# Modulated transformer trunk with FFNs, retention, and attention over latents and context

A Trainium2 kernel in Tile, and a series of changes to it. Each change is traced through the code, then its result is given.

The kernel runs in two passes: `write_down` records every allocation and engine call in a `Plan`, and `plan.issue()` then issues them by priced readiness once their recorded dependencies are counted down. Tokens are handled as three chunks, 512 and 512 latent and 256 context, and `gemm_fm` and `gemm_tm` accumulate three products per step in PSUM from F32R high and low parts. ScalarE applies activations and copies, VectorE does norms, reductions and recurrences, GpSimd takes some elementwise multiplies, and the sync queue moves data. Projections pass through DRAM scratch such as `dsc`, `bsc` and `csc` to the retention and attention stages. Tiles share slots by tag (`ms` has two, `m2` three, the PSUM tags `g` and `t` four each), and tracked accesses order readers, writers and slot reuse.

## The inputs

The reference program's inputs, by name, type and shape:

~~~text
x_prompt: float32 [1, 256, 1024]
x_sample: float32 [1, 1024, 1024]
cache_b_k: float32 [1, 1, 256, 2, 64]
cache_b_v: float32 [1, 1, 256, 2, 64]
cache_c_k: float32 [1, 1, 256, 4, 64]
cache_c_v: float32 [1, 1, 256, 4, 64]
state_lru: float32 [1, 1, 2, 256]
state_ret: float32 [1, 1, 2, 4, 64, 64]
c: float32 [1, 1024]
c_ctx: float32 [1024]
w_mod: float32 [1, 1024, 9216]
b_mod: float32 [1, 9216]
norm_g: float32 [1, 3, 1024]
ffn_w_in: float32 [1, 2, 1024, 5632]
ffn_w_out: float32 [1, 2, 2816, 1024]
w_in: float32 [1, 1024, 2816]
w_out: float32 [1, 1024, 1024]
conv_w: float32 [1, 4, 256]
conv_b: float32 [1, 256]
lru_w_r: float32 [1, 2, 4, 64, 64]
lru_b_r: float32 [1, 2, 256]
lru_w_i: float32 [1, 2, 4, 64, 64]
lru_b_i: float32 [1, 2, 256]
lru_lambda: float32 [1, 2, 256]
gqa_qn: float32 [1, 64]
gqa_kn: float32 [1, 64]
nat_qn: float32 [1, 64]
nat_kn: float32 [1, 64]
nat_bias: float32 [1, 4, 15, 31]
ret_decay: float32 [1, 2, 4]
ret_gn: float32 [1, 256]
~~~

## The kernel

This version passes the check below. Parts that the changes do not touch are left out, as marked.

~~~python
import heapq
import numpy as np
import concourse.bass as bass
import concourse.tile as tile
from concourse import mybir
F32 = mybir.dt.float32
F32R = mybir.dt.float32r
AF = mybir.ActivationFunctionType
ALU = mybir.AluOpType
AX = mybir.AxisListType
PSUM = bass.MemoryType.PSUM
DRAM = bass.MemoryType.DRAM
P = 128
D = 1024
KT = 8
NLAT = 1024
NCTX = 256
T = NLAT + NCTX
FF = 2816
NFF = FF // P
EPS = 1e-6
CHUNKS = [(0, 512), (512, 512), (1024, 256)]
CO = NLAT + 3
KR0 = [0, 0, 0, 2, 4, 6, 8, 8]
SM_FIELDS = [
# ... lines 26 to 28 left out
SM = {}
# ... lines 30 to 33 left out
NSM = _o
def tok_chunk(t):
    return (t // 4, (t % 4) * P)
ROW = 1 << 24
TABLE = {AF.Silu: 1, AF.Sqrt: 2, AF.Exp: 3, AF.Sigmoid: 4, AF.Gelu_apprx_tanh: 5}
class View:
    __slots__ = ("tile", "off", "dims", "chain", "dtype")
    def __init__(self, tile_, off, dims, chain, dtype):
        self.tile, self.off, self.dims, self.chain, self.dtype = tile_, off, dims, chain, dtype
    @property
    def shape(self):
        return [n for n, _ in self.dims]
    def _with(self, off, dims, *step):
        return View(self.tile, off, dims, self.chain + (step,), self.dtype)
    def __getitem__(self, key):
# ... lines 49 to 69 left out
    def rearrange(self, pattern, **sizes):
        left, right = (self._groups(s) for s in pattern.split("->"))
        at = {}
        for (n, st), g in zip(self.dims, left):
            known = 1
            for a in g:
                known *= sizes.get(a, 1)
            ns = [sizes.get(a, n // known) for a in g]
            for a, m in zip(reversed(g), reversed(ns)):
                at[a] = (m, st)
                st *= m
        dims = []
        for g in right:
            n, st = 1, 0
            for a in reversed(g):
                m, s = at[a]
                assert n == 1 or m == 1 or s == n * st, pattern
                st = s if n == 1 else st
                n *= m
            dims.append((n, st))
        return self._with(self.off, dims, "rearrange", pattern, sizes)
    @staticmethod
    def _groups(s):
# ... lines 93 to 103 left out
        return out
    def to_broadcast(self, shape):
        dims = [(m, 0 if n == 1 else st) for (n, st), m in zip(self.dims, shape)]
        return self._with(self.off, dims, "to_broadcast", shape)
    def bitcast(self, dt):
        v = self._with(self.off, self.dims, "bitcast", dt)
        v.dtype = dt
        return v
# ... lines 112 to 139 left out
    def __init__(self, kind, arg, seq):
        self.kind, self.arg, self.seq = kind, arg, seq
        self.eng = self.call = None
        self.cost = self.ready = self.end = 0.0
        self.deps, self.outs, self.nin, self.table = set(), [], 0, 0
class VTile:
    def __init__(self, pool, shape, dt, name, tag, bufs):
        self.pool, self.shape, self.dt, self.name, self.tag, self.bufs = pool, shape, dt, name, tag, bufs
        self.rows = pool.kw.get("space") != DRAM
        self.hist, self.users, self.left, self.last, self.real = [], [], 0, 0.0, None
        self.stop = {}
class VPool:
    def __init__(self, plan, kw):
        self.plan, self.kw, self.users, self.real, self.cm = plan, kw, [], None, None
    def tile(self, shape, dt, name, tag=None, bufs=None):
        t = VTile(self, list(shape), dt, name, tag or name, bufs or self.kw.get("bufs", 1))
        node = self.plan.node("alloc", t)
        node.deps.add(self.open)
        t.alloc = node
        dims, st = [], 1
        for n in reversed(shape[1:]):
            dims.insert(0, (n, st))
            st *= n
        return View(t, 0, [(shape[0], ROW if t.rows else st)] + dims, (), dt)
class Engine:
    def __init__(self, plan, name, real):
        self.plan, self.name, self.real = plan, name, real
    def __getattr__(self, meth):
        return lambda *a, **k: self.plan.record(self.name, self.real, meth, a, k)
class Plan:
    def __init__(self, tc):
        nc = tc.nc
        self.after = None
        self.tc, self.nodes, self.offset, self.mem, self.log = tc, [], 0, None, []
        self.V, self.S, self.G, self.TE, self.Q = (
            Engine(self, n, e) for n, e in (("V", nc.vector), ("S", nc.scalar), ("G", nc.gpsimd),
                                            ("T", nc.tensor), ("Q", nc.sync)))
    def node(self, kind, arg):
        n = Node(kind, arg, len(self.nodes) + self.offset)
        n.order = len(self.nodes)
        self.nodes.append(n)
        return n
    def pool(self, **kw):
        p = VPool(self, kw)
        p.open = self.node("open", p)
        if self.mem is not None:
            p.open.deps.add(self.mem)
        self.mem = p.open
        return p
    def close(self, p):
        n = self.node("close", p)
        n.deps.update(p.users)
        n.deps.add(self.mem)
        self.mem = n
    def record(self, eng, real, meth, a, k):
        n = self.node("op", None)
        n.eng, n.call = eng, (real, meth, a, k)
# ... lines 197 to 235 left out
    def issue(self):
# ... lines 237 to 259 left out
        def done(n, end):
            n.end = end
            for o in n.outs:
                lat = LAT_SAME.get(n.eng, 0.0) if n.eng == o.eng else LAT if n.eng and o.eng else 0.0
                o.ready = max(o.ready, end + lat)
                o.nin -= 1
                if o.nin == 0:
                    arrive(o)
        def arrive(n):
# ... lines 269 to 277 left out
            elif n.kind == "open":
                p = n.arg
                p.cm = self.tc.tile_pool(**p.kw)
# ... lines 281 to 287 left out
        def give(key):
            tg = tags[key]
            while tg["free"] and tg["wait"] and tg["wait"][0][0] == nxt[key][0]:
# ... lines 291 to 296 left out
                t.real = t.pool.real.tile(t.shape, t.dt, name=t.name, **kw)
# ... lines 298 to 305 left out
        while todo[0] < total:
# ... lines 307 to 332 left out
            cost = n.cost
            if e == "S" and n.table not in (0, table[0]):
                cost += 1.28
                table[0] = n.table
            real, meth, a, k = n.call
            f = lambda v: v.real() if isinstance(v, View) else v
            getattr(real, meth)(*[f(v) for v in a], **{q: f(v) for q, v in k.items()})
            todo[0] += 1
# ... lines 341 to 353 left out
                    tags[key]["free"].append(t.last)
                    t.real = None
                    give(key)
        for p in reversed(opened):
            p.cm.__exit__(None, None, None)
        self.time = max(free.values())
LAT = 0.4
LAT_SAME = {"V": 0.12, "S": 0.1, "G": 0.1}
SWITCH = 300
def price(eng, meth, a, k):
    def size(v):
        n = 1
        for m in v.shape[1:]:
            n *= m
        return n
    def psum(*vs):
        return any(isinstance(v, View) and v.tile.pool.kw.get("space") == PSUM for v in vs)
    if eng == "Q":
        n = 4
        for m in a[0].shape:
            n *= m
        return n / 360e3
    if eng == "T":
        full = a[1].dtype == F32
        if meth == "transpose":
            return 0.107 if full else 0.056
        n = size(a[2])
        if full:
            if a[0].off >= ROW and size(a[1]) < 128:
                return 0.1
            return max(4 * n / 2400, 0.213) + 0.002
        return (n if n >= 256 else 4 * n) / 2400 + 0.0025
    n = max(size(v) for v in a[:2] if hasattr(v, "shape"))
    if eng == "S":
        return 0.1 + n * 0.00084 + (0.09 if meth == "activation" and "bias" in k else 0.0)
    if eng == "G":
        return 0.13 + n * (0.0034 if meth in ("tensor_copy", "tensor_scalar") else 0.0021)
    base = 0.128 if psum(*a[:3]) else 0.068
    if meth in ("memset", "tensor_copy", "tensor_scalar") and not psum(*a[:2]):
        return base + n * 0.00053
    if meth == "reciprocal":
        return base + n * 0.0066
    return base + n * 0.00104
def trunk_kernel(tc: tile.TileContext, I: dict, O: dict):
    plan = Plan(tc)
    write_down(plan, I, O)
    with tc.manual_schedule():
        plan.issue()
    return plan
def write_down(plan, I, O):
# ... lines 404 to 414 left out
    def T5(dt=F32, name="t5t"):
        return t5.tile([P, W5], dt, name=name, tag="t5")
    def M2(dt=F32, name="m2t"):
        return m2.tile([P, 512], dt, name=name, tag="m2", bufs=3)
    def MS(dt=F32, name="mst"):
        return m2.tile([P, 512], dt, name=name, tag="ms", bufs=2)
    ident = cp.tile([P, P], F32, name="ident")
    ones = cp.tile([P, P], F32, name="ones")
    small = cp.tile([P, NSM], F32, name="small")
    eps = cp.tile([P, 1], F32, name="eps")
    cs32 = cp.tile([P, KT, 32], F32, name="cs32")
    modT = cp.tile([P, 9, KT, 2], F32, name="modT")
    scl = cp.tile([P, 3, KT, 2], F32, name="scl")
    def smv(name, i=0, n=1):
        o, w = SM[name]
        return small[:, o + i:o + i + n]
    def load_split(src, n=1024):
        raw = wp.tile([P, 1024], F32, name="raw", tag="raw", bufs=2)
        hi = wp.tile([P, 1024], F32R, name="whi", tag="whi", bufs=4)
        lo = wp.tile([P, 1024], F32R, name="wlo", tag="wlo", bufs=4)
        dma(raw[:, :n], src)
        S.copy(hi[:, :n], raw[:, :n])
        V.tensor_tensor(lo[:, :n], raw[:, :n], hi[:, :n].bitcast(F32), ALU.subtract)
        return hi, lo
    def split(hi, lo, src):
        S.copy(hi, src)
        V.tensor_tensor(lo, src, hi.bitcast(F32), ALU.subtract)
# ... lines 442 to 457 left out
    def PG(name="pg"):
        return pG.tile([P, 512], F32, name=name, tag="g", bufs=4)
    def PT_(dt=F32, name="ptb"):
        return pT.tile([P, 512], dt, name=name, tag="t", bufs=4)
    def mod_finish(s):
        if s % 3 == 1:
            n = s // 3
            V.scalar_tensor_tensor(
                scl[:, n].rearrange("p k v -> p (k v)"), modT[:, s].rearrange("p k v -> p (k v)"), 1.0,
                scl[:, n].rearrange("p k v -> p (k v)"), ALU.add, ALU.mult)
        if s in (2, 8):
            V.tensor_scalar(modT[:, s], modT[:, s], 0.5, None, ALU.mult)
    cb = cbp.tile([P, 2, D], F32, name="cb")
    def mod_section_dve(s, f):
        part = cbp.tile([P, 2, 2], F32, name="part", tag="part")
        for hf in range(2):
            w = cbp.tile([P, 512], F32, name="wh", tag="wh")
# ... lines 475 to 485 left out
    b1p = cp.tile([P, KT], F32, name="b1p")
    V.tensor_scalar(b1p, smv("bmod", 8, 8), 1.0, None, ALU.add)
    def mod_tile(ws):
        ps = PT_(name="mps")
        for kk in range(KT // 2):
            for s in range(2):
                for h in range(2):
                    q, k = 32 * (2 * s + h), 2 * kk + h
                    TE.matmul(ps[q:q + 32, 0:P], cs32[:, k, :], ws[s][:, k * P:(k + 1) * P],
                              start=(kk == 0), stop=(kk == KT // 2 - 1))
        msb = rp.tile([P, P], F32, name="msb", tag="msb", bufs=2)
        S.copy(msb, ps[:, 0:P])
        TE.transpose(ps[:, P:2 * P], msb, ident)
        mt = rp.tile([P, 2, 2], F32, name="mt", tag="mt")
        V.tensor_reduce(mt, ps[:, P:2 * P].rearrange("p (s h e) -> p s e h", s=2, h=2)[:, :, 0:2, :], AX.X, ALU.add)
        return mt
    def mod_first(f):
# ... lines 503 to 510 left out
        return at
    def norm_chunk(n, hh, hl, c, on_pool=6):
        norm_stats(hl, c, on_pool)
        for d in range(KT):
            norm_h(n, hh, hl, c, d)
    stats = {}
    def norm_stats(hl, c, on_pool=6):
        t0, w = CHUNKS[c]
        nb = w // P
        acc = [None, None]
        sqs = hp.tile([P, KT, w], F32, name=f"sq{c}", tag=f"hl{c}")
        hl[c] = None
        for d in range(KT):
            sq = sqs[:, d, :]
            S.activation(sq, x[d][:, t0:t0 + w], AF.Square)
            i = 0 if d < on_pool else 1
            if acc[i] is None:
                acc[i] = sq
            else:
                (G if i == 0 else V).tensor_tensor(acc[i], acc[i], sq, ALU.add)
        if acc[0] is not None:
            V.tensor_tensor(acc[1], acc[1], acc[0], ALU.add)
        st = PT_(name="nst")
        for tb in range(nb):
            TE.matmul(st[:, tb:tb + 1], acc[1][:, tb * P:(tb + 1) * P], ones[:, 0:1], start=True, stop=True)
        rt = rp.tile([P, 4], F32, name="rt", tag="rt")
        S.activation(rt[:, :nb], st[:, :nb], AF.Sqrt, bias=eps, scale=1.0 / D)
        V.reciprocal(rt[:, :nb], rt[:, :nb])
        rs = PT_(name="nrs")
        for tb in range(nb):
            dg = rp.tile([P, P], F32, name="dg", tag="dg", bufs=4)
            V.tensor_scalar(dg, ident, rt[:, tb:tb + 1], None, ALU.mult)
            TE.matmul(rs[:, tb * P:(tb + 1) * P], ones, dg, start=True, stop=True)
        stats[c] = rs
        hl[c] = hp.tile([P, KT, w], F32R, name=f"hl{c}", tag=f"hl{c}")
    def norm_h(n, hh, hl, c, d):
        t0, w = CHUNKS[c]
        v = 1 if c == 2 else 0
        t = M2(name="nt")
        V.scalar_tensor_tensor(t[:, :w], x[d][:, t0:t0 + w], scl[:, n, d, v:v + 1], stats[c][:, :w],
                               ALU.mult, ALU.mult)
        S.activation(hh[c][:, d, :], t[:, :w], AF.Identity, bias=modT[:, 3 * n, d, v:v + 1])
        V.scalar_tensor_tensor(hl[c][:, d, :], t[:, :w], modT[:, 3 * n, d, v:v + 1],
                               hh[c][:, d, :].bitcast(F32), ALU.add, ALU.subtract)
    def new_h(low=False):
        hh = [hp.tile([P, KT, w], F32R, name=f"hh{c}", tag=f"hh{c}") for c, (_, w) in enumerate(CHUNKS)]
        if not low:
            return hh, [None] * 3
        hl = [hp.tile([P, KT, w], F32R, name=f"hl{c}", tag=f"hl{c}") for c, (_, w) in enumerate(CHUNKS)]
        return hh, hl
    def gemm_fm(ps, whi, wlo, hh, hl, c, ks=range(KT)):
        w = CHUNKS[c][1]
        for k in ks:
            ws = slice(k * P, (k + 1) * P)
            TE.matmul(ps[:, :w], whi[:, ws], hh[c][:, k, :], start=(k == 0), stop=False)
            TE.matmul(ps[:, :w], whi[:, ws], hl[c][:, k, :], start=False, stop=False)
            TE.matmul(ps[:, :w], wlo[:, ws], hh[c][:, k, :], start=False, stop=(k == KT - 1))
    BL = 2
    def ffn(n, gate, hh, hl, after_block=None, done=None, after_unit=None, first=None):
        nb = NFF // BL
        for b in range(nb):
            js = [b * BL + jj for jj in range(BL)]
            wab, us = {}, {}
            def fetch(j):
                wab[j] = (load_split(I["w1"][n, j, 0]), load_split(I["w1"][n, j, 1]))
            def unit(j, c):
                t0, w = CHUNKS[c]
                if b == 0 and c == 0:
                    if j == js[0]:
                        p4 = [PG("p4") for _ in range(2 * BL)]
                        for k in range(KT):
                            for i, ps in enumerate(p4):
                                gemm_fm(ps, *wab[js[i // 2]][i % 2], hh, hl, c, (k,))
                        us["ps"] = p4
                    pa, pb = us["ps"][2 * (j - js[0]):2 * (j - js[0]) + 2]
                else:
                    pa, pb = PG("pa"), PG("pb")
                    gemm_fm(pa, *wab[j][0], hh, hl, c)
                    gemm_fm(pb, *wab[j][1], hh, hl, c)
                u = MS(name="silu")
                S.activation(u[:, :w], pa[:, :w], AF.Silu)
# ... lines 592 to 632 left out
    def load_x(c):
        t0, n = CHUNKS[c]
        for d in range(KT):
            dma(x[d][:, t0:t0 + n], I["xT"][:, d, t0:t0 + n])
    def first(c, fetch, wab, js):
        if c == 0:
            norm_stats(hl, 0, 2)
            for d in range(KT):
                at = mod_first(d)
                if d in (0, 1):
                    fetch(js[d])
                if d == XAT:
                    plan.after = at
                    load_x(1)
                    plan.after = None
                norm_h(0, hh, hl, 0, d)
            norm_stats(hl, 1, 3)
            for d in range(KT):
                norm_h(0, hh, hl, 1, d)
            plan.after = at
            load_x(2)
# ... lines 654 to 656 left out
        elif c == 1:
            norm_chunk(0, hh, hl, 2, 3)
            for f in range(0, KT, 2):
                ws = []
                for i in range(2):
                    w = wp.tile([P, 1024], F32, name="raw", tag="raw", bufs=2)
                    dma(w, I["wmod012"][2, f + i])
                    ws.append(w)
                mt = mod_tile(ws)
                V.tensor_tensor(modT[:, 2, f:f + 2], mt, smv("bmod", 16 + f, 2)[:, :, None].to_broadcast([P, 2, 2]),
                                ALU.add)
            mod_finish(2)
    XAT = 3
    mods = [(sec, f) for sec in range(3, 9) for f in range(KT)]
    lo_, _ = SM["lam"]
    vv = small[:, lo_:lo_ + 12]
    tiny = cp.tile([P, 10, 12], F32, name="tiny")
    nl = tiny[:, 7, 0:4]
    pl = tiny[:, 8, 0:4]
    lg = tiny[:, 9, 0:8]
    xi = cp.tile([P, 2, 4], F32, name="xi")
    zeta = cp.tile([P, 2, 4], F32, name="zeta")
    g128 = cp.tile([P, 8], F32, name="g128")
    def tables():
# ... lines 681 to 697 left out
        for dr in range(2):
            S.activation(xi[:, dr], lg[:, 4 * dr:4 * dr + 4], AF.Exp, scale=smv("pos", dr))
            S.activation(zeta[:, dr], lg[:, 4 * dr:4 * dr + 4], AF.Exp, scale=smv("pos", 2 + dr))
        S.activation(g128, lg, AF.Exp, scale=128.0)
        V.tensor_scalar(zeta, zeta, 0.125, None, ALU.mult)
    def after(b):
        if b == 0:
            pass
        if b == 2:
            tables()
    nu = [0]
    def after_unit():
        nu[0] += 1
        while mods and nu[0] * 48 >= (49 - len(mods)) * 58:
            plan.offset += 500
            mod_section_dve(*mods.pop(0))
            plan.offset -= 500
    xs = dp.tile([KT, P, T], F32, name="xs")
    h2 = {}
    def done1(c):
        t0, w = CHUNKS[c]
        if not h2:
            h2[0] = new_h()
        norm_chunk(1, *h2[0], c)
        for d in range(KT):
            dma(xs[d][:, t0:t0 + w], x[d][:, t0:t0 + w])
# ... lines 724 to 732 left out
    Mt = sp.tile([P, 4, P], F32, name="Mt", bufs=1)
# ... lines 734 to 761 left out
    W = CO + NCTX
    SEG = [(0, 512), (512, 512), (CO, 256)]
    hfin = sp.tile([P, 2, 2], F32, name="hfin", bufs=1)
    ysc = dp.tile([4, P, T], F32, name="ysc")
# ... lines 766 to 814 left out
    wpool_g = [gwt[:, 0:512], gwt[:, 512:1024]]
    def gemm_tm(ps, wts, nk, n, t):
        c, o = tok_chunk(t)
        for k in range(KT):
            hi, lo = wts[k // nk]
            ks = slice((k % nk) * n, (k % nk) * n + n)
            TE.matmul(ps[:, :n], hh[c][:, k, o:o + P], hi[:, ks], start=(k == 0), stop=False)
            TE.matmul(ps[:, :n], hl[c][:, k, o:o + P], hi[:, ks], start=False, stop=False)
            TE.matmul(ps[:, :n], hh[c][:, k, o:o + P], lo[:, ks], start=False, stop=(k == KT - 1))
    sfin = sp.tile([P, 4, 64], F32, name="sfin", bufs=1)
    dsc = dp.tile([2, 10, P, 384], F32, name="dsc")
    gsc = dp.tile([2, P, T], F32, name="gsc")
    def d_gemm(p):
        w = load_split(I["wfm"][4 + p])
        for c, (t0, n) in enumerate(CHUNKS):
            ps = PG("pgd")
            gemm_fm(ps, *w, hh, hl, c)
            g = MS(name="graw")
            S.copy(g[:, :n], ps[:, :n])
            dma(gsc[p][:, t0:t0 + n], g[:, :n])
        wts = [load_split(I["wd"][p, kk], 768) for kk in range(4)]
        for t in range(10):
            ps = PG("pd")
            gemm_tm(ps, wts, 2, 384, t)
            r = MS(name="draw")
            (S.copy if t % 2 else V.tensor_copy)(r[:, :384], ps[:, :384])
            dma(dsc[p, t], r[:, :384])
    def d_load(p):
        gd, qt, kt, vt = T5(name="gd"), T5(name="dq"), T5(name="dk"), T5(name="dv")
        for i, dst in enumerate((qt, kt, vt)):
            dma(dst[:, :T].rearrange("p (t e) -> p t e", e=P),
                              dsc[p, :, :, i * P:(i + 1) * P].rearrange("t p e -> p t e"))
        dma(gd[:, :T], gsc[p])
        S.activation(gd[:, :T], gd[:, :T], AF.Silu)
        return gd, qt, kt, vt
    def d_process(p, gd, qt, kt, vt):
        osb = T5(name="dosb")
        Sb = T5(name="dstate")[:, :1280].rearrange("p (e t d) -> p e t d", e=2, d=64)
        Sst = [Sb[:, 0], Sb[:, 1]]
        for e in range(2):
            h = 2 * p + e
            es = slice(64 * e, 64 * e + 64)
            st = Sst[e]
            dma(st[0:64, 0, :], I["st_ret"][0, h])
            dma(st[64:128, 7, :], I["st_ret"][1, h])
            V.memset(st[0:64, 8, :], 0.0)
            V.memset(st[64:128, 9, :], 0.0)
            up = PT_(name="dup")
            upc = PT_(name="dupc")
            for t in range(10):
                kz = sp.tile([P, 2, 64], F32, name="kz", tag="kz", bufs=3)
                ksl = kt[:, t * P + 64 * e:t * P + 64 * e + 64]
                for dr in range(2):
                    G.tensor_scalar(kz[:, dr], ksl, zeta[:, dr, h:h + 1], None, ALU.mult)
                dst = up[:, t * 64:(t + 1) * 64] if t < 8 else upc[:, (t - 8) * 64:(t - 7) * 64]
                TE.matmul(dst, kz.rearrange("p a b -> p (a b)"), vt[:, t * P + 64 * e:t * P + 64 * e + 64],
                          start=True, stop=True)
            def step(out, prev, u, sl, dr):
                V.scalar_tensor_tensor(out, prev, g128[sl, 4 * dr + h:4 * dr + h + 1], u, ALU.mult, ALU.add)
            f_, b_ = slice(0, 64), slice(64, 128)
            for i in range(7):
                step(st[f_, i + 1], st[f_, i], up[f_, i * 64:(i + 1) * 64], f_, 0)
                j = 7 - i
                step(st[b_, j - 1], st[b_, j], up[b_, j * 64:(j + 1) * 64], b_, 1)
            step(st[f_, 9], st[f_, 8], upc[f_, 0:64], f_, 0)
            step(st[b_, 8], st[b_, 9], upc[b_, 64:128], b_, 1)
            step(sfin[f_, h], st[f_, 9], upc[f_, 64:128], f_, 0)
            step(sfin[b_, h], st[b_, 8], upc[b_, 0:64], b_, 1)
        for t in range(10):
            ts_ = slice(t * P, (t + 1) * P)
            po = PT_(name="dpo")
            psS = PT_(name="dps")
            qx = sp.tile([P, 2, 2, 64], F32, name="qx", tag="qx", bufs=2)
            TE.transpose(po[:, 128:256], qt[:, ts_], ident)
            TE.transpose(po[:, 256:384], kt[:, ts_], ident)
            qkT = sp.tile([P, 2, P], F32, name="qkT", tag="qkT", bufs=2)
            S.copy(qkT.rearrange("p a b -> p (a b)"), po[:, 128:384])
            for e in range(2):
                h = 2 * p + e
                es = slice(64 * e, 64 * e + 64)
                sT = psS[:, 0:P] if e == 0 else po[:, 384:512]
                TE.matmul(sT, qkT[es, 1], qkT[es, 0], start=True, stop=True)
                for dr in range(2):
                    G.tensor_scalar(qx[:, e, dr], qt[:, t * P + 64 * e:t * P + 64 * e + 64],
                                    xi[:, dr, h:h + 1], None, ALU.mult)
                TE.transpose(psS[:, 256 + e * P:256 + (e + 1) * P], qx[:, e].rearrange("p a b -> p (a b)"), ident)
            sm = sp.tile([P, 2, P], F32, name="smk", tag="smk", bufs=2)
            V.tensor_tensor(sm[:, 0], psS[:, 0:P], Mt[:, 2 * p], ALU.mult)
            V.tensor_tensor(sm[:, 1], po[:, 384:512], Mt[:, 2 * p + 1], ALU.mult)
            qxT = sp.tile([P, 2, P], F32, name="qxT", tag="qxT", bufs=2)
            S.copy(qxT.rearrange("p a b -> p (a b)"), psS[:, 256:512])
            for e in range(2):
                o = po[:, 64 * e:64 * e + 64]
                TE.matmul(o, sm[:, e], vt[:, t * P + 64 * e:t * P + 64 * e + 64], start=True, stop=False)
                TE.matmul(o, qxT[:, e], Sst[e][:, t], start=False, stop=True)
            S.copy(osb[:, ts_], po[:, 0:128])
        stt = sp.tile([P, 20, 6], F32, name="bst", tag="bst", bufs=1)
        mv = sp.tile([P, 20, 2], F32, name="bmv", tag="bmv", bufs=1)
# ... lines 913 to 917 left out
        rs = sp.tile([P, 20], F32, name="brs", tag="brs", bufs=1)
        S.activation(rs, mv[:, :, 1], AF.Sqrt, bias=eps)
        V.reciprocal(rs, rs)
        V.tensor_tensor(ov, ov, mv[:, :, 0:1].to_broadcast([P, 20, 64]), ALU.subtract)
        V.tensor_tensor(ov, ov, rs[:, :, None].to_broadcast([P, 20, 64]), ALU.mult)
        for t0 in range(0, 10, 4):
            n = min(4, 10 - t0)
            pt = PT_(name="dpt2")
            for i in range(n):
                TE.transpose(pt[:, i * P:(i + 1) * P], osb[:, (t0 + i) * P:(t0 + i + 1) * P], ident)
            sl = slice(t0 * P, (t0 + n) * P)
            V.scalar_tensor_tensor(gd[:, sl], pt[:, :n * P], smv("gn", p), gd[:, sl], ALU.mult, ALU.mult)
        dma(ysc[2 + p], gd[:, :T])
    bwq = nrm.tile([P, 6, 64], F32, name="bwq", bufs=1)
    cwq = nrm.tile([P, 8, 64], F32, name="cwq", bufs=1)
    dma(bwq, I["bwq"])
    dma(cwq, I["cwq"])
    V.tensor_scalar(bwq[:, 0:4], bwq[:, 0:4], 0.125, None, ALU.mult)
    V.tensor_scalar(cwq[:, 0:4], cwq[:, 0:4], 0.125, None, ALU.mult)
    def head_norm(raw, nh, wq):
        sq = M2(name="hsq")
        n = nh * 64
        G.tensor_tensor(sq[:, :n], raw[:, :n], raw[:, :n], ALU.mult)
        ss = nrm.tile([P, 8], F32, name="hss", tag="hss", bufs=4)
        V.tensor_reduce(ss[:, :nh], sq[:, :n].rearrange("p (h e) -> p h e", e=64), AX.X, ALU.add)
        S.activation(ss[:, :nh], ss[:, :nh], AF.Sqrt, bias=eps, scale=1.0 / 64)
        V.reciprocal(ss[:, :nh], ss[:, :nh])
        rv = raw[:, :n].rearrange("p (h e) -> p h e", e=64)
        V.tensor_tensor(rv, rv, ss[:, :nh, None].to_broadcast([P, nh, 64]), ALU.mult)
        V.tensor_tensor(rv, rv, wq[:, :nh], ALU.mult)
    csc = dp.tile([10, P, 768], F32, name="csc")
    bsc = dp.tile([10, P, 512], F32, name="bsc")
    def c_gemm():
        wts = [load_split(I["wc"][kk]) for kk in range(4)]
        for t in range(10):
            ps = PG("pc_")
            gemm_tm(ps, wts, 2, 512, t)
            raw = MS(name="craw")
            S.copy(raw, ps)
            head_norm(raw, 8, cwq)
            dma(csc[t][:, 0:512], raw)
            if t >= 8:
                dma(O["ck"][(t - 8) * P:(t - 7) * P, :], raw[:, 256:512])
        wts = [load_split(I["wcv"][kk]) for kk in range(2)]
        for t in range(10):
            ps = PG("pcv")
            gemm_tm(ps, wts, 4, 256, t)
            raw = MS(name="cvraw")
            V.tensor_copy(raw[:, 0:256], ps[:, 0:256])
            dma(csc[t][:, 512:768], raw[:, 0:256])
            if t >= 8:
                dma(O["cv"][(t - 8) * P:(t - 7) * P, :], raw[:, 0:256])
    def b_gemm():
        wts = [load_split(I["wb"][kk]) for kk in range(4)]
        for t in range(10):
            ps = PG("pb_")
            gemm_tm(ps, wts, 2, 512, t)
            raw = MS(name="braw")
            S.copy(raw, ps)
            head_norm(raw, 6, bwq)
            if t < 8:
                rope = nrm.tile([P, 2, 32, 2], F32, name="rope", tag="rope", bufs=2)
                dma(rope.rearrange("p a f two -> p (a f two)"), I["rope"][:, t * P:(t + 1) * P])
                rv = raw[:, :384].rearrange("p (h f two) -> p h f two", h=6, two=2)
                t2 = M2(name="rt2")
                t2v = t2[:, :384].rearrange("p (h f two) -> p h f two", h=6, two=2)
                G.tensor_tensor(t2v, rv[:, :, :, ::-1], rope[:, 1:2].to_broadcast([P, 6, 32, 2]), ALU.mult)
                V.tensor_tensor(rv, rv, rope[:, 0:1].to_broadcast([P, 6, 32, 2]), ALU.mult)
                V.tensor_tensor(raw[:, 0:384], raw[:, 0:384], t2[:, 0:384], ALU.add)
            else:
                r0 = (t - 8) * P
                dma(O["bk"][r0:r0 + P, :], raw[:, 256:384])
                dma(O["bv"][r0:r0 + P, :], raw[:, 384:512])
            dma(bsc[t], raw)
    a_process(0)
    d_gemm(0)
# ... lines 994 to 999 left out
    for h in range(4):
        dma(O["ret"][:, h], sfin[:, h])
    closed(t5)
    closed(sp)
    ap = pool(name="ap", bufs=2)
    bp = pool(name="bp", bufs=1)
    identr = ap.tile([P, P], F32R, name="identr", bufs=1)
    V.tensor_copy(identr, ident)
    def PS2():
        return pS.tile([P, 1024], F32, name="ps2", tag="s2", bufs=2)
    def PS1():
        return PT_(name="ps1").rearrange("p (a b) -> p a b", a=2)
    def PTB(dt=F32):
        return PT_(dt, "ptb2")
    def PY():
        return PT_(name="py")[:, 0:P]
    def load_q(src, t, pr):
        q = ap.tile([P, P], F32, name="qld", tag="qld", bufs=3)
        dma(q, src[t][:, pr * P:(pr + 1) * P])
        qv = q.rearrange("p (h e) -> p h e", e=64)
        q3 = ap.tile([P, 2, 3, 64], F32R, name="q3", tag="q3", bufs=2)
# ... lines 1021 to 1023 left out
        qT = ap.tile([P, 2, 2, P], F32R, name="qT", tag="qT", bufs=2)
# ... lines 1025 to 1031 left out
    def qk(out, qT, e, kap):
        TE.matmul(out, qT[:, e, 0], kap, start=True, stop=False)
        TE.matmul(out, qT[:, e, 1], kap, start=False, stop=True)
    def pv(grp, pr, t, probs, vtiles):
# ... lines 1036 to 1038 left out
        for e in range(2):
            vt = vtiles(e)
            pT = ap.tile([P, T], F32, name="pT", tag="pT", bufs=3)
            for g0 in range(0, len(vt), 4):
                pt = PTB()
                g = vt[g0:g0 + 4]
                for i, (ko, kn, _) in enumerate(g):
                    TE.transpose(pt[:kn, i * P:(i + 1) * P], probs[e][:, ko:ko + kn], ident)
                i = 0
                while i < len(g):
                    j = i
                    kn = g[i][1]
                    while j < len(g) and g[j][1] == kn:
                        j += 1
                    eng = V.tensor_copy if g0 == 4 and e == 1 else S.copy
                    eng(pT[:kn, (g0 + i) * P:(g0 + j) * P], pt[:kn, i * P:j * P])
                    i = j
            pts.append((pT, vt))
        nv = len(pts[0][1])
        for i in range(nv):
            for e in range(2):
                pT, vt = pts[e]
                ko, kn, vap = vt[i]
                TE.matmul(py[64 * e:64 * e + 64, :], vap, pT[:kn, i * P:(i + 1) * P],
                          start=(i == 0), stop=(i == nv - 1))
        fi = 2 * grp + pr
        split(yh[c][:, fi, o:o + P], yl[c][:, fi, o:o + P], py)
    def softmax_tail(probs, sums, n):
        rs = ap.tile([P, 2], F32, name="rsm", tag="rsm")
        V.tensor_reduce(rs, sums, AX.X, ALU.add)
        V.reciprocal(rs, rs)
        for e in range(2):
            V.tensor_scalar(probs[e][:, :n], probs[e][:, :n], rs[:, e:e + 1], None, ALU.mult)
    def new_probs():
        return [ap.tile([P, T], F32, name="prob", tag="prob", bufs=4) for _ in range(2)]
    def k_stage():
        kr = M2(name="kr")[:, :256]
        kd = ap.tile([P, T], F32R, name="kd", tag="prob", bufs=4)
        return kr, kd[:, :512]
    def load_k(src, nkv, lat, cxt, t):
        kr, kd = k_stage()
        dma(kr[:, 0:64 * nkv], src[t][:, 256:256 + 64 * nkv])
        kd = kd.rearrange("p (h a e) -> p h a e", h=4, a=2)
        split(kd[:, :nkv, 0], kd[:, :nkv, 1], kr[:, 0:64 * nkv].rearrange("p (h e) -> p h e", e=64))
        pt = PTB(F32R)
        for kv in range(nkv):
            TE.transpose(pt[:, kv * P:(kv + 1) * P], kd[:, kv].rearrange("p a b -> p (a b)"), identr)
        for kv in range(nkv):
            if t >= 8:
                dst = cxt[:, kv * 256 + (t - 8) * P:kv * 256 + (t - 7) * P]
            else:
                dst = lat[kv][:, t * P:(t + 1) * P]
            (S.copy if kv % 2 else V.tensor_copy)(dst, pt[:, kv * P:(kv + 1) * P].bitcast(F32))
    def cache_keys(src, lat, h):
        kc, kh = k_stage()
        dma(kc, src[h])
        S.copy(lat[h][0:64, NLAT:T], kc[0:64])
        S.copy(kh[64:128, 0:256], kc[64:128])
        V.tensor_tensor(lat[h][64:128, NLAT:T], kc[64:128], kh[64:128, 0:256].bitcast(F32), ALU.subtract)
    bkC = bp.tile([P, 512], F32R, name="bkC")
    bkT = [bp.tile([P, T], F32R, name=f"bkT{h}") for h in range(2)]
    bv = bp.tile([P, T], F32, name="bv")
    bvc = bp.tile([P, 2, P], F32, name="bvc")
    C_ = {}
    class Ctx:
        def __init__(self, grp, src, t, pr, kT, vap):
            self.grp, self.src, self.t, self.pr, self.kT, self.vap = grp, src, t, pr, kT, vap
        def prep(self):
            self.qT = load_q(self.src, self.t, self.pr)
        def front(self):
            s1 = PS1()
            for e in range(2):
                qk(s1[:, e], self.qT, e, self.kT(2 * self.pr + e))
            nm = ap.tile([P, 2], F32, name="nm", tag="nm")
            V.tensor_reduce(nm, s1, AX.X, ALU.max, negate=True)
            sums = ap.tile([P, 2, 1], F32, name="sums1", tag="sums1")
            self.probs = new_probs()
# ... lines 1116 to 1118 left out
        def back(self):
            pv(self.grp, self.pr, self.t, self.probs,
               lambda e: [(i * P, P, self.vap(2 * self.pr + e, i)) for i in range(2)])
    class Gqa:
        def __init__(self, t, pr):
            self.t, self.pr = t, pr
        def prep(self):
            self.qT = load_q(bsc, self.t, self.pr)
        def front(self):
# ... lines 1128 to 1131 left out
            nm1 = ap.tile([P, 2], F32, name="nm1", tag="nm1")
            V.tensor_reduce(nm1, s1, AX.X, ALU.max, negate=True)
            nm2 = ap.tile([P, 2], F32, name="nm2", tag="nm2")
            nm = ap.tile([P, 2], F32, name="nmb", tag="nmb")
            sums = ap.tile([P, 2, 2], F32, name="sums2", tag="sums2")
# ... lines 1137 to 1146 left out
        def back(self):
            pr = self.pr
            pv(1, pr, self.t, self.probs,
               lambda e: [(i * P, P, bv[:, i * P + 64 * pr:i * P + 64 * pr + 64]) for i in range(8)]
               + [(NLAT + i * P, P, bvc[:, i, 64 * pr:64 * pr + 64]) for i in range(2)])
    bias_of = {}
    def load_bias(pr):
        bi = C_["p"].tile([P, 1152], F32, name="bint", tag="bint", bufs=1)
        be = []
        for e in range(2):
            b = C_["p"].tile([P, 896], F32, name="bedge", tag="bedge", bufs=2)
            dma(b, I["bedge"][2 * pr + e])
            dma(bi[:, e * 576:(e + 1) * 576], I["bint"][2 * pr + e])
            be.append(b)
        bias_of[pr] = (bi, be)
    class Nat:
        def __init__(self, pr, i):
            self.pr, self.i = pr, i
            self.kr0 = KR0[i]
            self.nrow = 9 if 2 <= i <= 5 else 8
        def prep(self):
            if self.i == 0:
                load_bias(self.pr)
            self.qT = load_q(csc, self.i, self.pr)
        def front(self):
# ... lines 1172 to 1176 left out
            mx = ap.tile([P, 2, 2], F32, name="mx", tag="mx")
            nm = ap.tile([P, 2], F32, name="nmc", tag="nmc")
            sums = ap.tile([P, 2, 2], F32, name="sums3", tag="sums3")
# ... lines 1180 to 1200 left out
        def back(self):
            pr, kr0, nrow = self.pr, self.kr0, self.nrow
            nk = 64 * nrow
            def vt(e):
                out = []
                for r in range(0, nrow - 1, 2):
# ... lines 1207 to 1217 left out
    for t in range(10):
        load_k(bsc, 2, bkT, bkC, t)
    for h in range(2):
        cache_keys(I["bkT"], bkT, h)
    units = [Gqa(t, pr) for t in range(8) for pr in range(2)]
    units += [Ctx(1, bsc, t, pr, lambda h: bkC[:, (h // 2) * 256:(h // 2) * 256 + 256],
                  lambda h, i: bv[:, (8 + i) * P + 64 * (h // 2):(8 + i) * P + 64 * (h // 2) + 64])
              for t in (8, 9) for pr in range(2)]
    nB = len(units)
    units += [Nat(pr, i) for pr in range(2) for i in range(8)]
    units += [Ctx(2, csc, t, pr, lambda h: C_['kc'][:, h * 256:h * 256 + 256],
                  lambda h, i: C_['v'][h // 2][:, (8 + i) * P + 64 * (h % 2):(8 + i) * P + 64 * (h % 2) + 64])
              for t in (8, 9) for pr in range(2)]
    def c_v():
        for pr in range(2):
            dma(C_['v'][pr].rearrange("p (t e) -> p t e", e=P),
                              csc[:, :, 512 + pr * P:512 + (pr + 1) * P].rearrange("t p e -> p t e"))
        dma(C_['vc'], I["cvc"])
    side = [c_v]
    side += [lambda t=t: load_k(csc, 4, C_['k'], C_['kc'], t) for t in range(10)]
    side += [lambda h=h: cache_keys(I["ckT"], C_['k'], h) for h in range(4)]
    c_gemm()
    closed(nrm)
# ... lines 1241 to 1243 left out
    C_["k"] = [cq.tile([P, T], F32R, name=f"ckT{h}") for h in range(4)]
    C_["kc"] = cq.tile([P, 1024], F32R, name="ckC")
    C_["v"] = [cq.tile([P, T], F32, name=f"cvv{p}") for p in range(2)]
    C_["vc"] = cq.tile([P, 2, 256], F32, name="cvc")
    closed(pG)
    pS = pool(name="psS", bufs=1, space=PSUM)
    yh, yl = new_h(True)
    def y_piece(i, c):
        t0, n = CHUNKS[c]
        r = MS(name="yraw")
        dma(r[:, :n], ysc[i][:, t0:t0 + n])
        fi = (0, 1, 6, 7)[i]
        split(yh[c][:, fi, :], yl[c][:, fi, :], r[:, :n])
    side += [lambda i=i, c=c: y_piece(i, c) for c in range(3) for i in range(4)]
    units[0].prep()
    units[1].prep()
# ... lines 1260 to 1273 left out
    closed(bp)
    closed(ap)
    closed(cq)
    closed(pS)
# ... lines 1278 to 1280 left out
    def T5(dt=F32, name="t5t"):
        return t5.tile([P, T], dt, name=name, tag="t5")
    h3 = {}
    def wo_unit(d, w, c):
        t0, n = CHUNKS[c]
        v = 1 if c == 2 else 0
        ps = PG("pwo")
        gemm_fm(ps, *w, yh, yl, c)
        V.scalar_tensor_tensor(x[d][:, t0:t0 + n], ps[:, :n], modT[:, 5, d, v:v + 1],
                               x[d][:, t0:t0 + n], ALU.mult, ALU.add)
# ... lines 1291 to 1305 left out
    def done2(c):
        t0, w = CHUNKS[c]
        for d in range(KT):
            dma(O["yT"][:, d, t0:t0 + w], x[d][:, t0:t0 + w])
# ... lines 1310 to 1313 left out
def _pack(inp):
    a = {k: np.ascontiguousarray(np.asarray(v)) for k, v in inp.items()}
    f = np.float32
    C = np.ascontiguousarray
# ... lines 1318 to 1329 left out
    def cols(cs, nk):
        n = len(cs)
        return C(w[:, cs].reshape(KT // nk, nk, P, n).transpose(0, 2, 1, 3).reshape(KT // nk, P, nk * n))
# ... lines 1333 to 1378 left out
    def kdup(k):
        kt = k.transpose(1, 2, 0)
        return C(np.concatenate([kt, kt], axis=1))
# ... lines 1382 to 1392 left out
    def blk(jt, jb):
        top = full[:, jt] if jt is not None else neg
        bot = full[:, jb] if jb is not None else neg
        return np.concatenate([top, bot], axis=1)
# ... lines 1397 to 1400 left out
_OUTS = {
# ... lines 1402 to 1404 left out
def _unpack(o):
    y = o["yT"].transpose(2, 1, 0).reshape(T, D)
    c = np.ascontiguousarray
    return (
        c(y[NLAT:][None]), c(y[:NLAT][None]),
        o["bk"].reshape(1, 1, NCTX, 2, 64), o["bv"].reshape(1, 1, NCTX, 2, 64),
        o["ck"].reshape(1, 1, NCTX, 4, 64), o["cv"].reshape(1, 1, NCTX, 4, 64),
        c(o["lru"].transpose(1, 2, 0).reshape(1, 1, 2, 256)),
        c(o["ret"].reshape(2, 64, 4, 64).transpose(0, 2, 1, 3)[None, None]),
    )
def kernel(**inputs):
# ... lines 1416 to 1419 left out
    for name, arr in _pack(inputs).items():
        arrays[f"in_{name}"] = arr
        ins[name] = nc.dram_tensor(f"in_{name}", arr.shape, mybir.dt.from_np(arr.dtype), kind="ExternalInput").ap()
    for name, shape in _OUTS.items():
        outs[name] = nc.dram_tensor(f"out_{name}", shape, F32, kind="ExternalOutput").ap()
# ... lines 1425 to 1429 left out
~~~

## The check

Each version is built for the chip and then run in the instruction-level simulator with its race detector on. The run must end, and the outputs must be finite and agree with the reference within bounds. A version can fail by a data race (a PSUM bank conflict among them), a semaphore race, a deadlock, NaN or inf, wrong values, a read of memory that it has not written, or a refusal by the build. The simulator fills memory that was never written with NaN and refuses most reads of bytes that still belong to an earlier tile. Tile gives a tile its slot at its first write; tiles of one tag take their slots in the order in which the code first writes them, while other ready work may be reordered; a deadlock over slots is found when the kernel is built.

## Change 1, to the kernel above

~~~diff
--- before.py
+++ after.py
@@ -357,7 +357,7 @@
         for p in reversed(opened):
             p.cm.__exit__(None, None, None)
         self.time = max(free.values())
-LAT = 0.4
+LAT = 0.17
 LAT_SAME = {"V": 0.12, "S": 0.1, "G": 0.1}
 SWITCH = 300
 def price(eng, meth, a, k):
@@ -518,10 +518,8 @@
         t0, w = CHUNKS[c]
         nb = w // P
         acc = [None, None]
-        sqs = hp.tile([P, KT, w], F32, name=f"sq{c}", tag=f"hl{c}")
-        hl[c] = None
         for d in range(KT):
-            sq = sqs[:, d, :]
+            sq = hl[c][:, d, :].bitcast(F32)
             S.activation(sq, x[d][:, t0:t0 + w], AF.Square)
             i = 0 if d < on_pool else 1
             if acc[i] is None:
@@ -552,10 +550,8 @@
         S.activation(hh[c][:, d, :], t[:, :w], AF.Identity, bias=modT[:, 3 * n, d, v:v + 1])
         V.scalar_tensor_tensor(hl[c][:, d, :], t[:, :w], modT[:, 3 * n, d, v:v + 1],
                                hh[c][:, d, :].bitcast(F32), ALU.add, ALU.subtract)
-    def new_h(low=False):
+    def new_h():
         hh = [hp.tile([P, KT, w], F32R, name=f"hh{c}", tag=f"hh{c}") for c, (_, w) in enumerate(CHUNKS)]
-        if not low:
-            return hh, [None] * 3
         hl = [hp.tile([P, KT, w], F32R, name=f"hl{c}", tag=f"hl{c}") for c, (_, w) in enumerate(CHUNKS)]
         return hh, hl
     def gemm_fm(ps, whi, wlo, hh, hl, c, ks=range(KT)):
@@ -1071,30 +1067,29 @@
             V.tensor_scalar(probs[e][:, :n], probs[e][:, :n], rs[:, e:e + 1], None, ALU.mult)
     def new_probs():
         return [ap.tile([P, T], F32, name="prob", tag="prob", bufs=4) for _ in range(2)]
-    def k_stage():
-        kr = M2(name="kr")[:, :256]
-        kd = ap.tile([P, T], F32R, name="kd", tag="prob", bufs=4)
-        return kr, kd[:, :512]
-    def load_k(src, nkv, lat, cxt, t):
-        kr, kd = k_stage()
-        dma(kr[:, 0:64 * nkv], src[t][:, 256:256 + 64 * nkv])
-        kd = kd.rearrange("p (h a e) -> p h a e", h=4, a=2)
-        split(kd[:, :nkv, 0], kd[:, :nkv, 1], kr[:, 0:64 * nkv].rearrange("p (h e) -> p h e", e=64))
+    def k_to_T(k_ap, nkv, dst):
+        kd = M2(F32R, "kd").rearrange("p (h a e) -> p h a e", h=4, a=2)
+        split(kd[:, :nkv, 0], kd[:, :nkv, 1], k_ap)
         pt = PTB(F32R)
         for kv in range(nkv):
             TE.transpose(pt[:, kv * P:(kv + 1) * P], kd[:, kv].rearrange("p a b -> p (a b)"), identr)
         for kv in range(nkv):
-            if t >= 8:
-                dst = cxt[:, kv * 256 + (t - 8) * P:kv * 256 + (t - 7) * P]
-            else:
-                dst = lat[kv][:, t * P:(t + 1) * P]
-            (S.copy if kv % 2 else V.tensor_copy)(dst, pt[:, kv * P:(kv + 1) * P].bitcast(F32))
+            (S.copy if kv % 2 else V.tensor_copy)(dst(kv), pt[:, kv * P:(kv + 1) * P].bitcast(F32))
+    def load_k(src, nkv, lat, cxt, t):
+        kr = MS(name="kr")
+        dma(kr[:, 0:64 * nkv], src[t][:, 256:256 + 64 * nkv])
+        if t >= 8:
+            dst = lambda h: cxt[:, h * 256 + (t - 8) * P:h * 256 + (t - 7) * P]
+        else:
+            dst = lambda h: lat[h][:, t * P:(t + 1) * P]
+        k_to_T(kr[:, 0:64 * nkv].rearrange("p (h e) -> p h e", e=64), nkv, dst)
     def cache_keys(src, lat, h):
-        kc, kh = k_stage()
-        dma(kc, src[h])
-        S.copy(lat[h][0:64, NLAT:T], kc[0:64])
-        S.copy(kh[64:128, 0:256], kc[64:128])
-        V.tensor_tensor(lat[h][64:128, NLAT:T], kc[64:128], kh[64:128, 0:256].bitcast(F32), ALU.subtract)
+        kc = MS(name="kcache")
+        dma(kc[:, 0:256], src[h])
+        S.copy(lat[h][0:64, NLAT:T], kc[0:64, 0:256])
+        kh = M2(F32R, "kch")
+        S.copy(kh[64:128, 0:256], kc[64:128, 0:256])
+        V.tensor_tensor(lat[h][64:128, NLAT:T], kc[64:128, 0:256], kh[64:128, 0:256].bitcast(F32), ALU.subtract)
     bkC = bp.tile([P, 512], F32R, name="bkC")
     bkT = [bp.tile([P, T], F32R, name=f"bkT{h}") for h in range(2)]
     bv = bp.tile([P, T], F32, name="bv")
@@ -1247,7 +1242,7 @@
     C_["vc"] = cq.tile([P, 2, 256], F32, name="cvc")
     closed(pG)
     pS = pool(name="psS", bufs=1, space=PSUM)
-    yh, yl = new_h(True)
+    yh, yl = new_h()
     def y_piece(i, c):
         t0, n = CHUNKS[c]
         r = MS(name="yraw")
~~~

The change lowers `LAT`, writes the squares of `norm_stats` into `hl[c]` itself instead of a separate `sqs` tile, and moves key staging to `MS` and `M2` tiles. Two things are to be checked: whether `norm_h` overwrites each `hl[c]` slice only after the statistics work has read the squares there, and whether the `ms` and `m2` slots can serve `kr`, `kd`, `kcache` and `kch` without a circular wait.

`norm_stats` writes the squares through `sq = hl[c][:, d, :].bitcast(F32)`, adds them into `acc`, and reads `acc[1]` in the matmuls into `st`. The line `hl[c] = hp.tile([P, KT, w], F32R, name=f"hl{c}", tag=f"hl{c}")` still stands after them, so `norm_h` writes a later tile of that tag, and `gemm_fm` reads that one. If it takes the same bytes, its first write follows every use of the squares. The data say the same: `norm_h` reads `stats[c]`, which comes from `dg`, `rt` and `st`. No square is lost early.

`load_k` takes one `kr` from the two `ms` slots and one `kd` from the three `m2` slots; `cache_keys` takes one `kcache` and one `kch` likewise. Each tile's last reader stands inside the call that made it, and `kd` needs 4 × 2 × 64 = 512 columns. A later tile therefore waits only on calls that stand earlier in the code, so every wait points backward and no circle closes. In the printed lines `LAT` enters only `o.ready`; `o.nin` still gates each call.

Verdict: it passes the check.

Result: the version passed the check.

## Change 2, to the kernel above

~~~diff
--- before.py
+++ after.py
@@ -667,6 +667,7 @@
                                 ALU.add)
             mod_finish(2)
     XAT = 3
+    KZ, QX = 2, 2
     mods = [(sec, f) for sec in range(3, 9) for f in range(KT)]
     lo_, _ = SM["lam"]
     vv = small[:, lo_:lo_ + 12]
@@ -851,24 +852,29 @@
         osb = T5(name="dosb")
         Sb = T5(name="dstate")[:, :1280].rearrange("p (e t d) -> p e t d", e=2, d=64)
         Sst = [Sb[:, 0], Sb[:, 1]]
+        both = [P, 2, 2, 64]
+        def weighted(eng, name, src, t, wts):
+            o = sp.tile([P, 2, 2, 64], F32, name=name, tag=name, bufs=2)
+            eng.tensor_tensor(o, src[:, t * P:(t + 1) * P].rearrange("p (e d) -> p e d", e=2)[:, :, None].to_broadcast(both),
+                              wts[:, :, 2 * p:2 * p + 2].rearrange("p r e -> p e r")[:, :, :, None].to_broadcast(both),
+                              ALU.mult)
+            return o
+        ups = [PT_(name="dup") for _ in range(2)]
+        upc = PT_(name="dupc")
+        for t in range(10):
+            kz = weighted(G if t % KZ else V, "kz", kt, t, zeta)
+            for e in range(2):
+                dst = ups[e][:, t * 64:(t + 1) * 64] if t < 8 else upc[:, (2 * e + t - 8) * 64:(2 * e + t - 7) * 64]
+                TE.matmul(dst, kz[:, e].rearrange("p a b -> p (a b)"), vt[:, t * P + 64 * e:t * P + 64 * e + 64],
+                          start=True, stop=True)
         for e in range(2):
             h = 2 * p + e
-            es = slice(64 * e, 64 * e + 64)
             st = Sst[e]
+            up = ups[e]
             dma(st[0:64, 0, :], I["st_ret"][0, h])
             dma(st[64:128, 7, :], I["st_ret"][1, h])
             V.memset(st[0:64, 8, :], 0.0)
             V.memset(st[64:128, 9, :], 0.0)
-            up = PT_(name="dup")
-            upc = PT_(name="dupc")
-            for t in range(10):
-                kz = sp.tile([P, 2, 64], F32, name="kz", tag="kz", bufs=3)
-                ksl = kt[:, t * P + 64 * e:t * P + 64 * e + 64]
-                for dr in range(2):
-                    G.tensor_scalar(kz[:, dr], ksl, zeta[:, dr, h:h + 1], None, ALU.mult)
-                dst = up[:, t * 64:(t + 1) * 64] if t < 8 else upc[:, (t - 8) * 64:(t - 7) * 64]
-                TE.matmul(dst, kz.rearrange("p a b -> p (a b)"), vt[:, t * P + 64 * e:t * P + 64 * e + 64],
-                          start=True, stop=True)
             def step(out, prev, u, sl, dr):
                 V.scalar_tensor_tensor(out, prev, g128[sl, 4 * dr + h:4 * dr + h + 1], u, ALU.mult, ALU.add)
             f_, b_ = slice(0, 64), slice(64, 128)
@@ -876,15 +882,15 @@
                 step(st[f_, i + 1], st[f_, i], up[f_, i * 64:(i + 1) * 64], f_, 0)
                 j = 7 - i
                 step(st[b_, j - 1], st[b_, j], up[b_, j * 64:(j + 1) * 64], b_, 1)
-            step(st[f_, 9], st[f_, 8], upc[f_, 0:64], f_, 0)
-            step(st[b_, 8], st[b_, 9], upc[b_, 64:128], b_, 1)
-            step(sfin[f_, h], st[f_, 9], upc[f_, 64:128], f_, 0)
-            step(sfin[b_, h], st[b_, 8], upc[b_, 0:64], b_, 1)
+            step(st[f_, 9], st[f_, 8], upc[f_, 128 * e:128 * e + 64], f_, 0)
+            step(st[b_, 8], st[b_, 9], upc[b_, 128 * e + 64:128 * e + 128], b_, 1)
+            step(sfin[f_, h], st[f_, 9], upc[f_, 128 * e + 64:128 * e + 128], f_, 0)
+            step(sfin[b_, h], st[b_, 8], upc[b_, 128 * e:128 * e + 64], b_, 1)
         for t in range(10):
             ts_ = slice(t * P, (t + 1) * P)
             po = PT_(name="dpo")
             psS = PT_(name="dps")
-            qx = sp.tile([P, 2, 2, 64], F32, name="qx", tag="qx", bufs=2)
+            qx = weighted(V if t % QX else G, "qx", qt, t, xi)
             TE.transpose(po[:, 128:256], qt[:, ts_], ident)
             TE.transpose(po[:, 256:384], kt[:, ts_], ident)
             qkT = sp.tile([P, 2, P], F32, name="qkT", tag="qkT", bufs=2)
@@ -894,9 +900,6 @@
                 es = slice(64 * e, 64 * e + 64)
                 sT = psS[:, 0:P] if e == 0 else po[:, 384:512]
                 TE.matmul(sT, qkT[es, 1], qkT[es, 0], start=True, stop=True)
-                for dr in range(2):
-                    G.tensor_scalar(qx[:, e, dr], qt[:, t * P + 64 * e:t * P + 64 * e + 64],
-                                    xi[:, dr, h:h + 1], None, ALU.mult)
                 TE.transpose(psS[:, 256 + e * P:256 + (e + 1) * P], qx[:, e].rearrange("p a b -> p (a b)"), ident)
             sm = sp.tile([P, 2, P], F32, name="smk", tag="smk", bufs=2)
             V.tensor_tensor(sm[:, 0], psS[:, 0:P], Mt[:, 2 * p], ALU.mult)
@@ -934,16 +937,17 @@
     dma(cwq, I["cwq"])
     V.tensor_scalar(bwq[:, 0:4], bwq[:, 0:4], 0.125, None, ALU.mult)
     V.tensor_scalar(cwq[:, 0:4], cwq[:, 0:4], 0.125, None, ALU.mult)
-    def head_norm(raw, nh, wq):
+    def head_norm(raw, ps, nh, wq):
         sq = M2(name="hsq")
         n = nh * 64
-        G.tensor_tensor(sq[:, :n], raw[:, :n], raw[:, :n], ALU.mult)
+        S.activation(sq[:, :n], ps[:, :n], AF.Square)
         ss = nrm.tile([P, 8], F32, name="hss", tag="hss", bufs=4)
         V.tensor_reduce(ss[:, :nh], sq[:, :n].rearrange("p (h e) -> p h e", e=64), AX.X, ALU.add)
         S.activation(ss[:, :nh], ss[:, :nh], AF.Sqrt, bias=eps, scale=1.0 / 64)
         V.reciprocal(ss[:, :nh], ss[:, :nh])
         rv = raw[:, :n].rearrange("p (h e) -> p h e", e=64)
-        V.tensor_tensor(rv, rv, ss[:, :nh, None].to_broadcast([P, nh, 64]), ALU.mult)
+        V.tensor_tensor(rv, ps[:, :n].rearrange("p (h e) -> p h e", e=64), ss[:, :nh, None].to_broadcast([P, nh, 64]),
+                        ALU.mult)
         V.tensor_tensor(rv, rv, wq[:, :nh], ALU.mult)
     csc = dp.tile([10, P, 768], F32, name="csc")
     bsc = dp.tile([10, P, 512], F32, name="bsc")
@@ -953,8 +957,7 @@
             ps = PG("pc_")
             gemm_tm(ps, wts, 2, 512, t)
             raw = MS(name="craw")
-            S.copy(raw, ps)
-            head_norm(raw, 8, cwq)
+            head_norm(raw, ps, 8, cwq)
             dma(csc[t][:, 0:512], raw)
             if t >= 8:
                 dma(O["ck"][(t - 8) * P:(t - 7) * P, :], raw[:, 256:512])
@@ -973,8 +976,8 @@
             ps = PG("pb_")
             gemm_tm(ps, wts, 2, 512, t)
             raw = MS(name="braw")
-            S.copy(raw, ps)
-            head_norm(raw, 6, bwq)
+            S.copy(raw[:, 384:512], ps[:, 384:512])
+            head_norm(raw, ps, 6, bwq)
             if t < 8:
                 rope = nrm.tile([P, 2, 32, 2], F32, name="rope", tag="rope", bufs=2)
                 dma(rope.rearrange("p a f two -> p (a f two)"), I["rope"][:, t * P:(t + 1) * P])
~~~

The change builds `kz` and `qx` for both heads with one broadcast multiply in `weighted`, shares one `upc` between heads, and makes `head_norm` read `ps` directly. Two things are to be checked: whether the `upc` columns and `weighted` axes give each `step` its own head, direction and block, and whether every column of `raw` is written before it is read or sent out.

`weighted` broadcasts the source as (e, 1, d) and the weights as (e, r, 1), so `o[:, e, r]` is head `2 * p + e` times direction `r`. The flattened `kz[:, e]` has direction 0 in columns 0 to 63 and direction 1 in 64 to 127, which become output partitions `f_` and `b_`. For `t` 8 and 9 the matmuls write `upc` columns 0 and 64 for head 0, and 128 and 192 for head 1. The steps read `128 * e` for block 8 and `128 * e + 64` for block 9, which are those columns. `ups` and `upc` hold three of four `t` slots.

`c_gemm` passes `nh` 8, so the first multiply writes all 512 columns of `raw` from `ps` before the `wq` multiply reads them. `b_gemm` passes 6: the multiply writes columns 0 to 383, and `S.copy(raw[:, 384:512], ps[:, 384:512])` writes the rest before `dma(bsc[t], raw)`. That multiply has one PSUM input, the most the Trainium skill's page "PSUM — Partial Sum Buffer" allows VectorE.

Verdict: it passes the check.

Result: the version passed the check.

## Change 3, on top of change 2

~~~diff
--- before.py
+++ after.py
@@ -946,8 +946,7 @@
         S.activation(ss[:, :nh], ss[:, :nh], AF.Sqrt, bias=eps, scale=1.0 / 64)
         V.reciprocal(ss[:, :nh], ss[:, :nh])
         rv = raw[:, :n].rearrange("p (h e) -> p h e", e=64)
-        V.tensor_tensor(rv, ps[:, :n].rearrange("p (h e) -> p h e", e=64), ss[:, :nh, None].to_broadcast([P, nh, 64]),
-                        ALU.mult)
+        V.tensor_tensor(rv, rv, ss[:, :nh, None].to_broadcast([P, nh, 64]), ALU.mult)
         V.tensor_tensor(rv, rv, wq[:, :nh], ALU.mult)
     csc = dp.tile([10, P, 768], F32, name="csc")
     bsc = dp.tile([10, P, 512], F32, name="bsc")
~~~

The change makes the first multiply in `head_norm` take its input from `rv`, a view of `raw`, instead of from `ps`. Two things are to be checked: whether `raw[:, :n]` already holds the projection when that multiply reads it, in both `c_gemm` and `b_gemm`, and whether `ss` is computed from the same values that the multiply scales.

In the version it starts from, `c_gemm` calls `head_norm(raw, ps, 8, cwq)` straight after `raw = MS(name="craw")`. `b_gemm` writes only `S.copy(raw[:, 384:512], ps[:, 384:512])` before its call with `nh` 6. The first multiply was the line that filled `raw[:, :n]` from `ps`. It now takes those columns as its own input, so nothing has put the projection there.

`ss` comes from `sq`, and `S.activation(sq[:, :n], ps[:, :n], AF.Square)` reads `ps`. The statistic belongs to the projection, while the multiply scales other bytes.

`ms` has two slots, and earlier tiles such as the `draw` tiles of `d_gemm` have used them. Columns 0 to 383 of `braw` have no writer ahead of the multiply, so it reads bytes that still belong to the earlier tile. `craw` has the same fault over 512 columns, but `load_k(bsc, 2, bkT, bkC, t)` uses `bsc` above the line `c_gemm()`, so the `braw` tiles come first. On a chip, stale values would be scaled and stored.

Verdict: it reads memory that it has not written, or goes out of bounds.

Result: the version read memory that it had not written, or went out of bounds.

~~~text
RuntimeError: Attempt to read data for sbuf tensor braw_9278 (id: 768) accessed memory that's potentially conflicting with
  - draw_9219 (line 297, 
~~~

## Change 4, on top of change 2

~~~diff
--- before.py
+++ after.py
@@ -882,10 +882,10 @@
                 step(st[f_, i + 1], st[f_, i], up[f_, i * 64:(i + 1) * 64], f_, 0)
                 j = 7 - i
                 step(st[b_, j - 1], st[b_, j], up[b_, j * 64:(j + 1) * 64], b_, 1)
-            step(st[f_, 9], st[f_, 8], upc[f_, 128 * e:128 * e + 64], f_, 0)
-            step(st[b_, 8], st[b_, 9], upc[b_, 128 * e + 64:128 * e + 128], b_, 1)
-            step(sfin[f_, h], st[f_, 9], upc[f_, 128 * e + 64:128 * e + 128], f_, 0)
-            step(sfin[b_, h], st[b_, 8], upc[b_, 128 * e:128 * e + 64], b_, 1)
+            step(st[f_, 9], st[f_, 8], upc[f_, 0:64], f_, 0)
+            step(st[b_, 8], st[b_, 9], upc[b_, 64:128], b_, 1)
+            step(sfin[f_, h], st[f_, 9], upc[f_, 64:128], f_, 0)
+            step(sfin[b_, h], st[b_, 8], upc[b_, 0:64], b_, 1)
         for t in range(10):
             ts_ = slice(t * P, (t + 1) * P)
             po = PT_(name="dpo")
@@ -900,6 +900,9 @@
                 es = slice(64 * e, 64 * e + 64)
                 sT = psS[:, 0:P] if e == 0 else po[:, 384:512]
                 TE.matmul(sT, qkT[es, 1], qkT[es, 0], start=True, stop=True)
+                for dr in range(2):
+                    G.tensor_scalar(qx[:, e, dr], qt[:, t * P + 64 * e:t * P + 64 * e + 64],
+                                    xi[:, dr, h:h + 1], None, ALU.mult)
                 TE.transpose(psS[:, 256 + e * P:256 + (e + 1) * P], qx[:, e].rearrange("p a b -> p (a b)"), ident)
             sm = sp.tile([P, 2, P], F32, name="smk", tag="smk", bufs=2)
             V.tensor_tensor(sm[:, 0], psS[:, 0:P], Mt[:, 2 * p], ALU.mult)
~~~

The change gives the four `upc` steps fixed columns for both heads and adds per-head `G.tensor_scalar` writes into `qx` before its transpose. Two things are to be checked: whether the `upc` columns that each `step` reads hold the products of head `e`, and whether the added writes leave in `qx[:, e, dr]` the values that the transpose needs, ordered after `weighted`.

The matmuls of the version it starts from write one shared `upc`: for `t` 8 and 9, head `e` goes to columns `(2 * e + t - 8) * 64`. Head 0 fills 0 to 127 and head 1 fills 128 to 255. The four steps now read columns 0 to 127 for both values of `e`. With `e` equal to 1 they decay by the `g128` of head `2 * p + 1` but add the products of head `2 * p`.

`weighted` writes all of `qx` first, with `qt` times `xi` for each head and direction. The added `G.tensor_scalar` writes the same product into `qx[:, e, dr]`, and the transpose of `qx[:, e]` follows it in the code, so the tracked accesses order write, rewrite and read. This place holds.

The columns are written, so no read is refused. For heads 1 and 3, `st[f_, 9]`, `st[b_, 8]` and both `sfin` halves carry another head's keys and values. The context blocks 8 and 9 and the stored `O["ret"]` states come out wrong, while the latent blocks use `ups[e]` and stay right.

Verdict: it gives wrong values.

Result: the version gave wrong values.

~~~text
output 0 (1, 256, 1024): relative error 4.008e-01 (under 2e-2 is asked for); farthest at (0, 115, 864): 250.5059356689453 for 87.73613739013672
output 1 (1, 1024, 1024): relative error 5.912e-06 (under 2e-2 is asked for); farthest at (0, 5, 975): 20.555194854736328 for 20.572566986083984
output 2 (1, 1, 256, 2, 64): relative error 1.886e-06 (under 2e-2 is asked for); farthest at (0, 0, 196, 1, 35): -58.84920120239258 for -58.84983444213867
output 3 (1, 1, 256, 2, 64): relative error 1.778e-06 (under 2e-2 is asked for); farthest at (0, 0, 85, 1, 2): -4.335952281951904 for -4.336036682128906
output 4 (1, 1, 256, 4, 64): relative error 1.881e-06 (under 2e-2 is asked for); farthest at (0, 0, 95, 2, 46): -103.60346984863281 for -103.60400390625
[cut]
~~~

## Change 5, to the kernel above

~~~diff
--- before.py
+++ after.py
@@ -876,10 +876,10 @@
                 step(st[f_, i + 1], st[f_, i], up[f_, i * 64:(i + 1) * 64], f_, 0)
                 j = 7 - i
                 step(st[b_, j - 1], st[b_, j], up[b_, j * 64:(j + 1) * 64], b_, 1)
-            step(st[f_, 9], st[f_, 8], upc[f_, 0:64], f_, 0)
-            step(st[b_, 8], st[b_, 9], upc[b_, 64:128], b_, 1)
-            step(sfin[f_, h], st[f_, 9], upc[f_, 64:128], f_, 0)
-            step(sfin[b_, h], st[b_, 8], upc[b_, 0:64], b_, 1)
+            step(st[f_, 9], st[f_, 8], upc[f_, 128 * e:128 * e + 64], f_, 0)
+            step(st[b_, 8], st[b_, 9], upc[b_, 128 * e + 64:128 * e + 128], b_, 1)
+            step(sfin[f_, h], st[f_, 9], upc[f_, 128 * e + 64:128 * e + 128], f_, 0)
+            step(sfin[b_, h], st[b_, 8], upc[b_, 128 * e:128 * e + 64], b_, 1)
         for t in range(10):
             ts_ = slice(t * P, (t + 1) * P)
             po = PT_(name="dpo")
~~~

The change offsets by `128 * e` the `upc` columns that the last four `step` calls of each head read in `d_process`. Two things are to be checked: whether the matmuls for head `e` write the `upc` columns that these steps read, and whether each step still pairs its direction, `f_` or `b_`, with the right context block.

Inside the loop over `e`, `upc = PT_(name="dupc")` makes a separate tile for each head. Its only writers are the matmuls with `t` 8 and 9, whose `dst` is `upc[:, (t - 8) * 64:(t - 7) * 64]`, columns 0 to 63 and 64 to 127 for either head. For head 0 the new offset is 0 and the steps read what was written. For head 1 the steps read columns 128 to 191 and 192 to 255, which no matmul writes in that tile.

Direction and block keep their pairing in the arithmetic: `f_` takes the lower 64 columns for `st[f_, 9]`, then the upper 64 for `sfin`, and `b_` takes them in reverse. The pairing is right, but at `e` equal to 1 it points 128 columns too far.

`PT_` gives a [128, 512] F32 tile in one of four `t` slots that earlier stages have used. Head 1's steps therefore read bytes of `dupc` that still belong to an earlier tile, and the simulator refuses that read. On a chip, the context states would take in leftover PSUM data.

Verdict: it reads memory that it has not written, or goes out of bounds.

Result: the version read memory that it had not written, or went out of bounds.

~~~text
RuntimeError: Attempt to read data for psum tensor dupc_8861 (id: 669) accessed memory that's potentially conflicting with
  - pgate_8832 (line 297, 
~~~
